# A change to a kernel

A Trainium2 kernel in raw Bass. Each change is traced through the code before it is run; then its result is given, and at the end why.

## The inputs

From the reference program:

~~~python
D_MODEL = 2048
BATCH = 1
SEQ = 256
DEPTH = 1
PLE_DIM = 256
CONV_DIM = 1024
CONV_K = 3
MLSTM_HEADS = 4
MLSTM_HEAD_DIM = 256
MLSTM_DIM = MLSTM_HEADS * MLSTM_HEAD_DIM
MLSTM_CHUNK = 128
MIX_DIM = CONV_DIM + MLSTM_DIM
IN_COLS = 3 * CONV_DIM + 4 * MLSTM_DIM + 2 * MLSTM_HEADS
PEER_HEADS = 8
PEER_N_KEYS = 128
PEER_N_EXPERTS = PEER_N_KEYS * PEER_N_KEYS
PEER_KEY_DIM = 256
PEER_HALF = PEER_KEY_DIM // 2
PEER_TOPK = 16
PEER_TOKEN_BLOCK = 128
EPS = 1e-6
kernel_name = "hybrid_conv_mlstm_peer_block"
_drawn_inputs = setup_inputs
def setup_inputs(seed: int = 0) -> dict:
    key = jax.random.key(seed)
    ks = jax.random.split(key, 17)
    nrm = jax.random.normal
    f32 = jnp.float32
    x = nrm(ks[0], (BATCH, SEQ, D_MODEL), f32)
    p = nrm(ks[1], (DEPTH, BATCH, SEQ, PLE_DIM), f32)
    norm_mix_g = 1.0 + 0.02 * nrm(ks[2], (DEPTH, D_MODEL), f32)
    w_in = nrm(ks[3], (DEPTH, D_MODEL, IN_COLS), f32) * D_MODEL ** -0.5
    conv_w = nrm(ks[4], (DEPTH, CONV_K, CONV_DIM), f32) * CONV_K ** -0.5
    gate_base = jnp.concatenate([jnp.full((DEPTH, MLSTM_HEADS), -2.0, f32),
                                 jnp.broadcast_to(jnp.linspace(3.0, 6.0, MLSTM_HEADS, dtype=f32), (DEPTH, MLSTM_HEADS))], axis=-1)
    mlstm_gate_b = gate_base + 0.1 * nrm(ks[5], (DEPTH, 2 * MLSTM_HEADS), f32)
    mlstm_norm_g = 1.0 + 0.02 * nrm(ks[6], (DEPTH, MLSTM_DIM), f32)
    w_out = nrm(ks[7], (DEPTH, MIX_DIM, D_MODEL), f32) * MIX_DIM ** -0.5
    norm_ffn_g = 1.0 + 0.02 * nrm(ks[8], (DEPTH, D_MODEL), f32)
    peer_wq = nrm(ks[9], (DEPTH, D_MODEL, PEER_HEADS * PEER_KEY_DIM), f32) * D_MODEL ** -0.5
    peer_keys = nrm(ks[10], (DEPTH, PEER_HEADS, 2, PEER_N_KEYS, PEER_HALF), f32) * PEER_HALF ** -0.5
    peer_u = nrm(ks[11], (DEPTH, PEER_N_EXPERTS, D_MODEL), f32) * D_MODEL ** -0.5
    peer_v = nrm(ks[12], (DEPTH, PEER_N_EXPERTS, D_MODEL), f32) * D_MODEL ** -0.5
    norm_ple_g = 1.0 + 0.02 * nrm(ks[13], (DEPTH, D_MODEL), f32)
    ple_w_gate = nrm(ks[14], (DEPTH, D_MODEL, D_MODEL), f32) * D_MODEL ** -0.5
    ple_w_proj = nrm(ks[15], (DEPTH, PLE_DIM, D_MODEL), f32) * PLE_DIM ** -0.5
    norm_final_g = 1.0 + 0.02 * nrm(ks[16], (D_MODEL,), f32)
    return {"x": x, "p": p, "norm_mix_g": norm_mix_g, "w_in": w_in, "conv_w": conv_w,
            "mlstm_gate_b": mlstm_gate_b, "mlstm_norm_g": mlstm_norm_g, "w_out": w_out,
            "norm_ffn_g": norm_ffn_g, "peer_wq": peer_wq, "peer_keys": peer_keys,
            "peer_u": peer_u, "peer_v": peer_v, "norm_ple_g": norm_ple_g,
            "ple_w_gate": ple_w_gate, "ple_w_proj": ple_w_proj, "norm_final_g": norm_final_g}
def setup_inputs(seed=0):
    import zlib
    import numpy as np
    out = dict(_drawn_inputs(seed))
    spreads = {}
    factors = {'mlstm_norm_g': 8.0,
     'norm_ffn_g': 8.0,
     'peer_wq': 7.313,
     'peer_keys': 7.284,
     'peer_u': 8.0,
     'peer_v': 7.266,
     'norm_ple_g': 8.0,
     'norm_final_g': 2.908}
    for name, (base, spread) in spreads.items():
        noise = np.random.default_rng([zlib.crc32(name.encode()), seed]).standard_normal(out[name].shape)
        drawn = base * np.exp(spread * noise) if base else spread * noise
        out[name] = __import__('jax').numpy.asarray(drawn.astype(out[name].dtype))
    for name, factor in factors.items():
        out[name] = (out[name] * factor).astype(out[name].dtype)
    return out
~~~

## The kernel

This version passes the check below. Parts that the changes do not touch are left out, as marked.

~~~python
from contextlib import ExitStack
import concourse.bass as bass
from concourse import mybir
F32 = mybir.dt.float32
F32R = mybir.dt.float32r
U32 = mybir.dt.uint32
ALU = mybir.AluOpType
ACT = mybir.ActivationFunctionType
AX = mybir.AxisListType
P = 128
D = 2048
S = 256
TT = S // P
KT = D // P
KQ = KT // 4
NB = 512
ROUND = 2 * NB
CONV = 1024
TAPS = 3
H, HD = 4, 256
HW = HD + 1
CT = CONV // P
PH, TOPK, NK = 8, 16, 128
CAND = TOPK * TOPK
SLOTS = PH * TOPK
PLE = 256
PT = PLE // P
EPS = 1e-6
FAR = -3.0e38
G = 4
GROUPS = SLOTS // G
RING = 4
# ... lines 33 to 39 stand in the diff
BLOCKS_OUT, BLOCKS_WQ, BLOCKS_PLE = 4, 4, 4
class Count:
    def __init__(self, engine, sem):
        self.engine, self.sem, self.n, self.steps = engine, sem, 0, 0
    def done(self, instruction):
        instruction.then_inc(self.sem, 1)
        self.n, self.steps = self.n + 1, self.steps + 1
    def wait(self):
        self.engine.wait_ge(self.sem, self.n)
# ... lines 49 to 51 left out
def build(nc, x, p, g_mix, w_in, conv_w, gate_b, g_mlstm, w_out, g_ffn, wq, keys, u_tab, v_tab,
          g_ple, w_gate, w_proj, g_final, out):
    ctx = ExitStack()
    with ctx:
        def sb(name, shape, dt=F32):
            return ctx.enter_context(nc.sbuf_tensor(name, shape, dt))
        def sem(name):
            return ctx.enter_context(nc.semaphore(name))
# ... lines 60 to 62 left out
        xn = sb("xn", [P, TT, D])
        xT_hi = sb("xT_hi", [P, KT, S], F32R)
        xT_lo = sb("xT_lo", [P, KT, S], F32R)
        pT = sb("pT", [P, PT, S])
# ... lines 67 to 75 left out
        qT = view(CT * S, "p (c t) -> p c t", t=S)
        kT = view(CT * S, "p (c t) -> p c t", t=S)
# ... lines 78 to 85 left out
        keys_raw = qT.rearrange("p c t -> p (c t)").rearrange("p (a c) -> p a c", c=P)
        p_raw = big[:, CT * S:CT * S + TT * PLE].rearrange("p (a c) -> p a c", a=TT)
# ... lines 88 to 101 stand in the diff
        scT = diag_e
        o_gain = scores1[:, TT * H:2 * TT * H, :].rearrange("p a n -> p (a n)")
        kN = tmp[:, :].rearrange("p (h d) -> p h d", h=H)
# ... lines 105 to 121 stand in the diff
        gates = sb("gates", [P, TT, 2 * H])
        abs_f = sb("abs_f", [P, TT, H])
        exp_f = sb("exp_f", [P, TT, H])
        log_f = sb("log_f", [P, TT, H])
        lf = sb("lf", [P, TT, H])
        bcum = sb("bcum", [P, TT, H])
# ... lines 128 to 131 left out
        mb = sb("mb", [P, 2 * H])
# ... lines 133 to 155 left out
        idx_now = [sb(f"idx_now{i}", [P, G], U32) for i in range(2)]
# ... lines 157 to 159 left out
        ps = [ctx.enter_context(nc.psum_tensor(f"ps{i}", [P, NB], F32)) for i in range(8)]
        x_in = [sem(f"x_in{t}") for t in range(TT)]
        small_in = [sem(f"small_in{i}") for i in range(6)]
        gain_in = [sem(f"gain_in{i}") for i in range(3)]
        final_in = sem("final_in")
        wp_in = sem("wp_in")
        raw_in = [sem(f"raw_in{i}") for i in range(RING)]
        hi_ready = sem("hi_ready")
        lo_ready = sem("lo_ready")
# ... lines 169 to 174 stand in the diff
        xT_a = sem("xT_a")
# ... lines 176 to 181 stand in the diff
        softplus = sem("softplus")
        lf_ready = sem("lf_ready")
        diag_e_ready = sem("diag_e_ready")
        mix_mm = sem("mix_mm")
# ... lines 186 to 198 left out
        yT_mm = sem("yT_mm")
        yT_a = sem("yT_a")
        yT_v = sem("yT_v")
        conv_ready = sem("conv_ready")
        conv_a = sem("conv_a")
        conv_v = sem("conv_v")
# ... lines 205 to 211 stand in the diff
        gate_exp = sem("gate_exp")
        idx_ready = sem("idx_ready")
        gate_c = sem("gate_c")
        u_in = [sem(f"u_in{i}") for i in range(G)]
        v_in = [sem(f"v_in{i}") for i in range(G)]
        u_used = sem("u_used")
        v_used = sem("v_used")
        act_ready = sem("act_ready")
        diag_ready = sem("diag_ready")
        peer_out = sem("peer_out")
        ple_mm = sem("ple_mm")
        sig_out = sem("sig_out")
        ple_used = sem("ple_used")
        ple_added = sem("ple_added")
# ... lines 226 to 228 left out
        dve_c = sem("dve_c")
# ... lines 230 to 244 stand in the diff
                sp.dma_start(raw[slot], src.rearrange("(k p) n -> p k n", p=P)
                             [:, quarter * KQ:(quarter + 1) * KQ, bass.ds(col, NB)]).then_inc(raw_in[slot], 16)
# ... lines 247 to 253 left out
            sp.wait_ge(conv_v, 2)
            sp.dma_start(g_rows, g_ffn.to_broadcast([P, D])).then_inc(gain_in[1], 16)
# ... lines 256 to 268 stand in the diff
                sp.dma_start(out[t * P:(t + 1) * P, :], xn[:, t, :]).then_inc(stored[t], 16)
            for t in range(TT):
                sp.wait_ge(stored[t], 16)
        @block.gpsimd
        def _(pool):
# ... lines 274 to 279 left out
            step.done(pool.memset(expert[:, TT * SLOTS:TT * SLOTS + G], 0))
# ... lines 281 to 291 stand in the diff
            def make_lo(n, slot):
                for part in range(HALVES):
                    buffer = (HALVES * slot + part) % SPLIT
# ... lines 295 to 325 stand in the diff
                for j in range(RING):
                    make_lo(i * RING + j, j)
        @block.tensor
        def _(pe):
# ... lines 330 to 332 left out
            pe.sem_inc(scores_out, 2)
            pe.sem_inc(sig_out, 4)
            pe.sem_inc(ple_used, 4)
# ... lines 336 to 353 stand in the diff
                for j in range(*halves):
                    wait_half(i, block0, j)
                    hi, lo = w_hi[j % SPLIT], w_lo[j % SPLIT]
                    for c in range(4):
                        out_c = ps[2 * b + c // 2][:, c % 2 * S:(c % 2 + 1) * S]
                        for k in range(KH):
                            kk = j * KH + k
                            nc.tensor.matmul(out_c, lo[:, k, c * P:(c + 1) * P], xT_hi[:, kk, :],
                                             start=(kk == 0 and c % 2 == 0), stop=False)
                            nc.tensor.matmul(out_c, hi[:, k, c * P:(c + 1) * P], xT_lo[:, kk, :],
                                             start=False, stop=False)
                            last = nc.tensor.matmul(out_c, hi[:, k, c * P:(c + 1) * P], xT_hi[:, kk, :],
                                                    start=False, stop=(kk == KT - 1 and c % 2 == 1))
                    last.then_inc(half_used, 1)
            def token_block(b, i, block0, order=ORDER_IN):
# ... lines 369 to 376 stand in the diff
                            kk = quarter * KQ + j % HALVES * KH + k
# ... lines 378 to 381 left out
                            last = nc.tensor.matmul(ps[2 * b + t][:, :], xT_hi[:, kk, t * P:(t + 1) * P], hi[:, k, :],
# ... lines 383 to 398 stand in the diff
            pe.wait_ge(small_in[4], 16)
            for t in range(TT):
                for k in range(PT):
# ... lines 402 to 407 stand in the diff
                    pe.wait_ge(setup_v, n)
# ... lines 409 to 428 stand in the diff
                    for d in range(2):
                        last = nc.tensor.matmul(
                            ps[6 + a][:, hh * P:(hh + 1) * P], qT[:, 2 * hh + d, a * P:(a + 1) * P],
# ... lines 432 to 439 stand in the diff
                    token_block(b, i * 2, 4 + b)
# ... lines 441 to 468 left out
            for hh in range(H):
                for d in range(2):
                    last = nc.tensor.matmul(ps[hh][:, 0:HW], qT[:, 2 * hh + d, P:2 * P], state[:, hh, d, :],
# ... lines 472 to 494 stand in the diff
                for t in range(TT):
# ... lines 496 to 508 left out
            pe.sem_inc(v_used, G)
            pe.wait_ge(scores_out, 6)
            for t in range(TT):
# ... lines 512 to 517 stand in the diff
                        for s in range(G):
                            pe.wait_ge(v_in[s], g * 16 + 16)
                            pe.wait_ge(diag_ready, g * G + (s + 1))
                            for n in range(4):
                                last = nc.tensor.matmul(ps[4 * t + n][:, :], v_diag[s],
# ... lines 523 to 529 stand in the diff
                    token_block(b, i * 2, PLE0 + b)
                    pe.wait_ge(ple_used, i * 4 + (2 * b + 2))
                    pe.wait_ge(wp_in, 16)
# ... lines 533 to 537 left out
                    last.then_inc(ple_mm, 1)
# ... lines 539 to 545 stand in the diff
            act.dma_start(o_gain, g_mlstm.to_broadcast([P, CONV])).then_inc(small_in[3], 16)
# ... lines 547 to 562 stand in the diff
                for part in range(HALVES):
                    act.wait_ge(half_used, n * HALVES + (part + 1))
                    nc.scalar.activation(w_hi[(HALVES * slot + part) % SPLIT][:, :, :],
                                         raw[slot][:, part * KH:(part + 1) * KH, :], ACT.Copy).then_inc(hi_ready, 1)
            def hi_quarters(first, last):
                for n in range(first, last):
                    make_hi(n // RING, n, n % RING)
            def hi_blocks(first, last):
                with act.Fori(first, last) as i:
                    for j in range(RING):
# ... lines 573 to 581 stand in the diff
            step.done(nc.scalar.activation(exp_f[:, :, :], abs_f[:, :, :], ACT.Exp, scale=-1.0))
            step.wait()
# ... lines 584 to 615 left out
            hi_blocks(9, 13)
# ... lines 617 to 636 stand in the diff
                    act.wait_ge(scores_mm, m - 1)
                act.wait_ge(half_used, through(WQ0 + m))
                for j in range(2):
                    nc.scalar.activation(q_heads[m % 2][:, 2 * j:2 * j + 2, :].rearrange("p c t -> p (c t)"),
# ... lines 641 to 652 stand in the diff
                at_m = q0 + RING * m + 2
# ... lines 654 to 669 left out
            for t in range(TT):
                if t == 0:
                    with act.Fori(0, UNITS // 2) as i:
                        for par in range(2):
                            g = i * 2 + par
                            act.wait_ge(now_used, g + 1)
                            nc.scalar.activation(scores_now[:, :, :], scores1[:, bass.ds(i * 4 + 2 * par, 2), :],
                                                 ACT.Copy).then_inc(now_ready, 1)
                            group(par, g)
                    gates_of(EARLY, UNITS)
# ... lines 680 to 693 stand in the diff
                    act.wait_ge(ple_added, 2 * (m - 1))
# ... lines 695 to 697 left out
            hi_quarters(q0 + 2, q0 + RING + 2)
# ... lines 699 to 726 stand in the diff
                dve.wait_ge(half_used, through(n))
                for j in range(2):
                    to = dst[:, 4 * b + 2 * j:4 * b + 2 * j + 2, :].rearrange("p c t -> p (c t)")
                    if scale is None:
                        v.tensor_copy(to, ps[2 * b + j][:, :]).then_inc(free_v, 1)
                    else:
# ... lines 733 to 760 stand in the diff
            for a in range(TT):
# ... lines 762 to 772 stand in the diff
                        out=pw[:, a * H + hh, :], in0=ps[4 + a][:, hh * P:(hh + 1) * P],
# ... lines 774 to 798 left out
            for a in range(TT):
                last = v.tensor_tensor(pw[:, a * H:(a + 1) * H, :], ps[6 + a][:, :].rearrange("p (h s) -> p h s", h=H),
# ... lines 801 to 838 left out
            for a in range(TT):
                for hh in range(H):
                    last = v.scalar_tensor_tensor(
# ... lines 842 to 850 left out
            dve.wait_ge(free_v, 4 + 24)
# ... lines 852 to 857 stand in the diff
                dve.wait_ge(free_v, 4 + 2 * (n + 1))
# ... lines 859 to 869 left out
                v.tensor_tensor(conv[:, four, :], conv[:, four, :], bT[:, four, :], ALU.mult).then_inc(conv_ready, 1)
                if b == 0:
# ... lines 872 to 882 stand in the diff
            for n in range(BLOCKS_OUT):
# ... lines 884 to 949 left out
            dve.wait_ge(pool_c, 6)
# ... lines 951 to 963 stand in the diff
                for s in range(G):
                    dve.wait_ge(u_in[s], g * 16 + 16)
                    v.tensor_tensor_reduce(out=u_rows[s], in0=u_rows[s], in1=xn[:, t, :], scale=1.0,
                                           scalar=0.0, op0=ALU.mult, op1=ALU.add,
                                           accum_out=dots[par][:, s:s + 1]).then_inc(u_used, 1)
# ... lines 969 to 976 left out
            for t in range(TT):
                if t == 0:
# ... lines 979 to 993 left out
                    softmax(EARLY, UNITS)
# ... lines 995 to 1002 stand in the diff
                dve.wait_ge(sig_out, 4 + 2 * (n + 1))
# ... lines 1004 to 1031 left out
~~~

## The check

Each version is built for the chip and then run in the instruction-level simulator with its race detector on. The run must end, and the outputs must be finite and agree with the reference within bounds. A version can fail by a data race, a semaphore race, a deadlock, NaN or inf, wrong values, a read of memory that it has not written, or a refusal by the build. The simulator fills memory that was never written with NaN and refuses most reads of bytes that still belong to an earlier tile. The race detector takes semaphore waits and drains, with what follows from them, as order. Queue order serves between TensorE's matmuls and transposes, except in the row-tile case below; on another engine it does not order a compute instruction's write after an earlier compute instruction's read, whatever the distance. It also counts as data races, when nothing orders them, two engines on one PSUM bank and 32-partition quadrant, reads included; two matmuls from different row tiles of one tiling mode into one bank and quadrant; and two Pool instructions in which different Q7 cores both read or both write the same 16 partitions, the cores being counted from each operand's start partition. A wait on an engine's compute instruction covers its earlier compute instructions. Most reads of SBUF or PSUM bytes last written under another tensor's name are refused, padding included.

## Change 1, to the kernel above

~~~diff
--- before.py
+++ after.py
@@ -33,7 +33,7 @@
 KH = KQ // 2
 HALVES = 2
 SPLIT = 4
-EARLY = 6
+EARLY = 4
 UNITS = TT * PH - EARLY
 UNIT_STEPS = 29
 Q_AT, B_AT, GATES_AT = 3072, 0, 7168
@@ -88,14 +88,13 @@
         u_rows = [big[:, i * D:(i + 1) * D] for i in range(G)]
         v_rows = [big[:, (G + i) * D:(G + i + 1) * D] for i in range(G)]
         g_rows = u_rows[0]
-        fin_rows = u_rows[1]
         wp = big[:, 2 * D:2 * D + PT * D].rearrange("p (k n) -> p k n", k=PT)
         q_heads = [v_rows[0][:, i * 4 * S:(i + 1) * 4 * S].rearrange("p (c t) -> p c t", t=S)
                    for i in range(2)]
         sig = [[v_rows[0][:, (2 * b + t) * NB:(2 * b + t + 1) * NB] for t in range(TT)] for b in range(2)]
         scores0 = sb("scores0", [P, 2, 4, NK])
         scores1 = sb("scores1", [P, 2 * UNITS, NK])
-        scores_now = sb("scores_now", [P, 2, NK])
+        ple_rows = scores1[:, 0:D // NK, :].rearrange("p a n -> p (a n)")
         tmp = sb("tmp", [P, 1024])
         pw = scores0[:, :, :, :].rearrange("p a h s -> p (a h) s")
         diag_e = scores1[:, 0:TT * H, :]
@@ -105,17 +104,20 @@
         v_diag = [tmp[:, i * P:(i + 1) * P] for i in range(G)]
         below_top = tmp[:, 512:512 + UNITS * TOPK]
         ident = sb("ident", [P, P])
-        tri = sb("tri", [P, P])
-        last_row = sb("last_row", [P, P])
+        mix_consts = sb("mix_consts", [P, 2, P])
+        tri = mix_consts[:, 0, :]
+        last_row = mix_consts[:, 1, :]
+        scores_now = mix_consts
         mask = sb("mask", [P, P])
         ones = sb("ones", [P, P])
         stack = sb("stack", [TAPS * CT, P])
         cols = sb("cols", [P, TAPS, CT])
-        gw = sb("gw", [P, KT, 2 * H])
-        gw_hi = sb("gw_hi", [P, KT, 2 * H], F32R)
-        gw_lo = sb("gw_lo", [P, KT, 2 * H], F32R)
+        gw = tmp[:, 256:256 + KT * 2 * H].rearrange("p (k n) -> p k n", k=KT)
+        gw_split = sb("gw_split", [P, KT, 2, 2 * H], F32R)
+        gT = tmp[0:4 * H, 0:S]
         gb = sb("gb", [P, 2 * H])
         eps = sb("eps", [P, 1])
+        sq_part = sb("sq_part", [P, TT, 4])
         sq_sum = sb("sq_sum", [P, TT])
         root = sb("root", [P, TT])
         rstd = sb("rstd", [P, TT])
@@ -169,6 +171,8 @@
         half_used = sem("half_used")
         consts = sem("consts")
         free_v = sem("free_v")
+        sq_parts = sem("sq_parts")
+        sum_ready = sem("sum_ready")
         sq_done = sem("sq_done")
         xn_ready = sem("xn_ready")
         tr_mm = sem("tr_mm")
@@ -176,6 +180,9 @@
         xT_v = sem("xT_v")
         gw_a = sem("gw_a")
         gw_v = sem("gw_v")
+        gT_mm = sem("gT_mm")
+        gT_v = sem("gT_v")
+        gates_mm = sem("gates_mm")
         setup_mm = sem("setup_mm")
         setup_v = sem("setup_v")
         abs_ready = sem("abs_ready")
@@ -205,7 +212,6 @@
         q_out = sem("q_out")
         scores_mm = sem("scores_mm")
         scores_out = sem("scores_out")
-        scores_used = sem("scores_used")
         now_ready = sem("now_ready")
         now_used = sem("now_used")
         below_ready = sem("below_ready")
@@ -230,15 +236,18 @@
         pool_c = sem("pool_c")
         passed_v, passed_p, passed_s = sem("passed_v"), sem("passed_p"), sem("passed_s")
         OUT0, WQ0, PLE0 = 14, 18, 22
+        Y_STEPS = (0, 2, 1, 3)
         ORDER_IN, ORDER_OUT = (0, 1, 2, 3), (2, 3, 0, 1)
         def through(n):
             return SPLIT + HALVES * RING * (n + 1)
+        def tr_bank(norm, s):
+            return ps[4 * (s // 4) + s % 4] if norm == 2 else ps[4 + s % 4]
         block = ctx.enter_context(nc.Block())
         @block.sync
         def _(sp):
-            for t in range(TT):
-                sp.dma_start(h[:, t, :], x[t * P:(t + 1) * P, :]).then_inc(x_in[t], 16)
+            sp.dma_start(h[:, 0, :], x[0:P, :]).then_inc(x_in[0], 16)
             sp.dma_start(g_rows, g_mix.to_broadcast([P, D])).then_inc(gain_in[0], 16)
+            sp.dma_start(h[:, 1, :], x[P:2 * P, :]).then_inc(x_in[1], 16)
             def load(slot, n, src, quarter, col):
                 sp.wait_ge(lo_ready, n * HALVES + HALVES)
                 sp.sem_inc(passed_s, 1)
@@ -256,13 +265,13 @@
             stream(wq, 0, BLOCKS_WQ, WQ0)
             for j in range(2):
                 load(j, PLE0 * RING + j, w_gate, j, 0)
-            sp.wait_ge(u_used, G + TT * SLOTS)
-            sp.dma_start(g_rows, g_ple.to_broadcast([P, D])).then_inc(gain_in[2], 16)
-            sp.dma_start(wp, w_proj.rearrange("(k p) n -> p k n", p=P)).then_inc(wp_in, 16)
+            sp.wait_ge(now_used, UNITS + 1)
+            sp.dma_start(ple_rows, g_ple.to_broadcast([P, D])).then_inc(gain_in[2], 16)
             sp.wait_ge(v_used, G + TT * SLOTS)
             for j in range(2, RING):
                 load(j, PLE0 * RING + j, w_gate, j, 0)
-            sp.dma_start(fin_rows, g_final.to_broadcast([P, D])).then_inc(final_in, 16)
+            sp.dma_start(wp, w_proj.rearrange("(k p) n -> p k n", p=P)).then_inc(wp_in, 16)
+            sp.dma_start(g_rows, g_final.to_broadcast([P, D])).then_inc(final_in, 16)
             stream(w_gate, NB, BLOCKS_PLE - 1, PLE0 + 1)
             for t in range(TT):
                 sp.wait_ge(out_ready, t + 1)
@@ -281,11 +290,11 @@
             step.wait()
             pool.affine_select(out=ident[:, :], in_=ident[:, :], compare_op=ALU.not_equal, fill=1.0,
                                base=0, pattern=[[-1, P]], channel_multiplier=1).then_inc(consts, 1)
-            pool.affine_select(out=tri[:, :], in_=ones[:, :], compare_op=ALU.is_ge, fill=0.0,
+            pool.affine_select(out=tri, in_=ones[:, :], compare_op=ALU.is_ge, fill=0.0,
                                base=0, pattern=[[1, P]], channel_multiplier=-1).then_inc(consts, 1)
             pool.affine_select(out=mask[:, :], in_=mask[:, :], compare_op=ALU.is_ge, fill=FAR,
                                base=0, pattern=[[-1, P]], channel_multiplier=1).then_inc(consts, 1)
-            pool.affine_select(out=last_row[:, :], in_=ones[:, :], compare_op=ALU.is_ge, fill=0.0,
+            pool.affine_select(out=last_row, in_=ones[:, :], compare_op=ALU.is_ge, fill=0.0,
                                base=-(P - 1), pattern=[[0, P]], channel_multiplier=1).then_inc(consts, 1)
             pool.iota(iota16[:, :], pattern=[[1, TOPK]], base=0, channel_multiplier=0,
                       allow_small_or_imprecise_dtypes=True).then_inc(consts, 1)
@@ -295,31 +304,39 @@
                     pool.wait_ge(hi_ready, n * HALVES + (part + 1))
                     pool.tensor_tensor(w_lo[buffer][:, :, :], raw[slot][:, part * KH:(part + 1) * KH, :],
                                        w_hi[buffer][:, :, :].bitcast(F32), ALU.subtract).then_inc(lo_ready, 1)
-            with pool.Fori(0, PLE0) as i:
+            def gather_u(par):
+                for s in range(G):
+                    pool.indirect_dma_start(
+                        out=u_rows[s], out_offset=None, in_=u_tab[:, :],
+                        in_offset=bass.IndirectOffsetOnAxis(ap=idx_now[par][:, s:s + 1], axis=0),
+                    ).then_inc(u_in[s], 16)
+            def gather_v(par, g):
+                for s in range(G):
+                    pool.wait_ge(v_used, g * G + (s + 1))
+                    pool.sem_inc(passed_p, 1)
+                    pool.indirect_dma_start(
+                        out=v_rows[s], out_offset=None, in_=v_tab[:, :],
+                        in_offset=bass.IndirectOffsetOnAxis(ap=idx_now[par][:, s:s + 1], axis=0),
+                    ).then_inc(v_in[s], 16)
+            def gather(par, g):
+                pool.wait_ge(idx_ready, g + 1)
+                pool.wait_ge(u_used, g * G + G)
+                pool.sem_inc(passed_p, 1)
+                gather_u(par)
+                gather_v(par, g)
+            with pool.Fori(0, PLE0 - 1) as i:
                 for j in range(RING):
                     make_lo(i * RING + j, j)
-            for j in range(2):
-                make_lo(PLE0 * RING + j, j)
+            pool.wait_ge(idx_ready, 1)
+            gather_u(0)
+            for j in range(RING + 2):
+                make_lo((PLE0 - 1) * RING + j, j % RING)
             pool.wait_ge(lo_ready, HALVES * RING * (PLE0 + 1))
-            for t in range(TT):
-                with pool.Fori(0, GROUPS // 2) as i:
-                    for par in range(2):
-                        g = i * 2 + (t * GROUPS + par)
-                        pool.wait_ge(idx_ready, g + 1)
-                        pool.wait_ge(u_used, g * G + G)
-                        pool.sem_inc(passed_p, 1)
-                        for s in range(G):
-                            pool.indirect_dma_start(
-                                out=u_rows[s], out_offset=None, in_=u_tab[:, :],
-                                in_offset=bass.IndirectOffsetOnAxis(ap=idx_now[par][:, s:s + 1], axis=0),
-                            ).then_inc(u_in[s], 16)
-                        for s in range(G):
-                            pool.wait_ge(v_used, g * G + (s + 1))
-                            pool.sem_inc(passed_p, 1)
-                            pool.indirect_dma_start(
-                                out=v_rows[s], out_offset=None, in_=v_tab[:, :],
-                                in_offset=bass.IndirectOffsetOnAxis(ap=idx_now[par][:, s:s + 1], axis=0),
-                            ).then_inc(v_in[s], 16)
+            gather_v(0, 0)
+            gather(1, 1)
+            with pool.Fori(1, TT * GROUPS // 2) as i:
+                for par in range(2):
+                    gather(par, i * 2 + par)
             for j in range(2, RING):
                 make_lo(PLE0 * RING + j, j)
             with pool.Fori(PLE0 + 1, PLE0 + BLOCKS_PLE) as i:
@@ -336,18 +353,17 @@
             pe.sem_inc(u_used, G)
             pe.sem_inc(now_used, 1)
             pe.wait_ge(consts, 5)
-            def transpose_norm(norm):
-                for s in range(8):
-                    t, q = s // 4, s % 4
-                    if q == 0:
-                        pe.wait_ge(xn_ready, norm * TT + t + 1)
-                    if s >= 4:
-                        pe.wait_ge(xT_v, norm * 8 + s - 3)
-                    for j in range(4):
-                        last = nc.tensor.transpose(ps[4 + q][:, j * P:(j + 1) * P],
-                                                   xn[:, t, (4 * q + j) * P:(4 * q + j + 1) * P], ident[:, :])
-                    last.then_inc(tr_mm, 1)
-                pe.wait_ge(xT_v, norm * 8 + 8)
+            def transpose_norm(norm, tiles=(0, 1)):
+                for t in tiles:
+                    pe.wait_ge(xn_ready, norm * TT + t + 1)
+                    for q in range(4):
+                        s = 4 * t + q
+                        if t and norm != 2:
+                            pe.wait_ge(xT_v, norm * 8 + s - 3)
+                        for j in range(4):
+                            last = nc.tensor.transpose(tr_bank(norm, s)[:, j * P:(j + 1) * P],
+                                                       xn[:, t, (4 * q + j) * P:(4 * q + j + 1) * P], ident[:, :])
+                        last.then_inc(tr_mm, 1)
             def wait_half(i, block0, half):
                 pe.wait_ge(lo_ready, i * (HALVES * RING) + (HALVES * RING * (block0 + 1) + half + 1))
             def channel_block(b, i, block0, halves=(0, HALVES * RING)):
@@ -369,8 +385,11 @@
                 for j in range(HALVES * RING):
                     quarter = order[j // HALVES]
                     wait_half(i, block0, j)
-                    if order == ORDER_OUT and quarter == 0 and j % HALVES == 0:
-                        pe.wait_ge(conv_v, 2)
+                    if order == ORDER_OUT and j % HALVES == 0:
+                        if quarter >= 2:
+                            pe.wait_ge(yT_v, 2 * (quarter - 1))
+                        else:
+                            pe.wait_ge(conv_v, quarter + 1)
                     hi, lo = w_hi[j % SPLIT], w_lo[j % SPLIT]
                     for t in range(TT):
                         for k in range(KH):
@@ -383,16 +402,13 @@
                                                     start=False, stop=(j == HALVES * RING - 1 and k == KH - 1))
                     last.then_inc(half_used, 1)
             transpose_norm(0)
+            pe.wait_ge(xT_v, 8)
             pe.wait_ge(gw_v, 1)
-            for t in range(TT):
-                for k in range(KT):
-                    gates_t = ps[4][:, t * 8:(t + 1) * 8]
-                    nc.tensor.matmul(gates_t, xT_lo[:, k, t * P:(t + 1) * P], gw_hi[:, k, :],
-                                     start=(k == 0 and t == 0), stop=False)
-                    nc.tensor.matmul(gates_t, xT_hi[:, k, t * P:(t + 1) * P], gw_lo[:, k, :], start=False, stop=False)
-                    last = nc.tensor.matmul(gates_t, xT_hi[:, k, t * P:(t + 1) * P], gw_hi[:, k, :],
-                                            start=False, stop=(k == KT - 1 and t == 1))
-            last.then_inc(setup_mm, 1)
+            for k in range(KT):
+                both = gw_split[:, k, :, :].rearrange("p z n -> p (z n)")
+                nc.tensor.matmul(ps[4][0:4 * H, 0:S], both, xT_lo[:, k, :], start=(k == 0), stop=False)
+                last = nc.tensor.matmul(ps[4][0:4 * H, 0:S], both, xT_hi[:, k, :], start=False, stop=(k == KT - 1))
+            last.then_inc(gT_mm, 1)
             pe.wait_ge(small_in[2], 16)
             rows = TAPS * CT
             nc.tensor.transpose(ps[5][:, 0:rows], stack[:, :], ident[0:rows, 0:rows]).then_inc(setup_mm, 1)
@@ -402,6 +418,11 @@
                     last = nc.tensor.transpose(ps[6][:, k * S + t * P:k * S + (t + 1) * P],
                                                p_raw[:, t, k * P:(k + 1) * P], ident[:, :])
             last.then_inc(setup_mm, 1)
+            pe.wait_ge(gT_v, 1)
+            for t in range(TT):
+                last = nc.tensor.transpose(ps[4][:, S + t * 4 * H:S + (t + 1) * 4 * H], gT[:, t * P:(t + 1) * P],
+                                           ident[0:4 * H, 0:4 * H])
+            last.then_inc(gates_mm, 1)
             pe.wait_ge(small_in[5], 16)
             for n, bank in enumerate((7, 5, 6, 7)):
                 if n:
@@ -409,20 +430,14 @@
                 for j in range(4):
                     last = nc.tensor.transpose(ps[bank][:, j * P:(j + 1) * P], keys_raw[:, 4 * n + j, :], ident[:, :])
                 last.then_inc(setup_mm, 1)
-            pe.wait_ge(lf_ready, 1)
-            nc.tensor.matmul(ps[4][:, 256:264], tri[:, :], lf[:, :, :].rearrange("p a h -> p (a h)"),
-                             start=True, stop=True).then_inc(setup_mm, 1)
             with pe.Fori(0, 2) as i:
                 for b in range(2):
                     pe.wait_ge(free_v, i * 4 + (2 * b + 2))
                     channel_block(b, i * 2, b)
-            pe.wait_ge(diag_e_ready, 1)
+            pe.wait_ge(lf_ready, 1)
             pe.wait_ge(setup_v, 6)
-            for a in range(TT):
-                last = nc.tensor.matmul(ps[4 + a][:, :], ones[:, :],
-                                        diag_e[:, a * H:(a + 1) * H, :].rearrange("p h s -> p (h s)"),
-                                        start=True, stop=True)
-            last.then_inc(mix_mm, 1)
+            nc.tensor.matmul(ps[4][:, 384:392], tri, lf[:, :, :].rearrange("p a h -> p (a h)"),
+                             start=True, stop=True).then_inc(setup_mm, 1)
             pe.wait_ge(free_v, 4 + 8)
             for a in range(TT):
                 for hh in range(H):
@@ -432,8 +447,14 @@
                             kT[:, 2 * hh + d, a * P:(a + 1) * P], start=(hh == 0 and d == 0),
                             stop=(hh == H - 1 and d == 1))
             last.then_inc(mix_mm, 1)
+            pe.wait_ge(diag_e_ready, 1)
+            for a in range(TT):
+                last = nc.tensor.matmul(ps[4 + a][:, :], ones[:, :],
+                                        diag_e[:, a * H:(a + 1) * H, :].rearrange("p h s -> p (h s)"),
+                                        start=True, stop=True)
+            last.then_inc(mix_mm, 1)
             pe.wait_ge(mb_ready, 1)
-            nc.tensor.matmul(ps[4][:, 0:2 * H], last_row[:, :], mb[:, :], start=True, stop=True).then_inc(mix_mm, 1)
+            nc.tensor.matmul(ps[4][:, 0:2 * H], last_row, mb[:, :], start=True, stop=True).then_inc(mix_mm, 1)
             with pe.Fori(0, 2) as i:
                 for b in range(2):
                     pe.wait_ge(free_v, i * 4 + (2 * b + 10))
@@ -472,23 +493,26 @@
                                             start=(d == 0), stop=(d == 1))
                 last.then_inc(bank_mm, 1)
             pe.wait_ge(bank_v, 8)
-            with pe.Fori(0, 3) as i:
-                for b in range(2):
-                    pe.wait_ge(free_v, i * 4 + (2 * b + 18))
-                    channel_block(b, i * 2, 8 + b)
+            def rounds(first, last):
+                with pe.Fori(first, last) as i:
+                    for b in range(2):
+                        pe.wait_ge(free_v, i * 4 + (2 * b + 18))
+                        channel_block(b, i * 2, 8 + b)
+            rounds(0, 2)
             pe.wait_ge(y_ready, 1)
-            for s in range(4):
+            for s in Y_STEPS:
                 for j in range(4):
                     c = s % 2 * 4 + j
                     last = nc.tensor.transpose(ps[4 + s][:, j * P:(j + 1) * P],
                                                o_sig[:, s // 2, c * P:(c + 1) * P], ident[:, :])
                 last.then_inc(yT_mm, 1)
-            pe.wait_ge(yT_v, 4)
+            rounds(2, 3)
             with pe.Fori(0, 2) as i:
                 for b in range(2):
                     pe.wait_ge(free_v, i * 4 + (2 * b + 30))
                     token_block(b, i * 2, OUT0 + b, ORDER_OUT)
             transpose_norm(1)
+            pe.wait_ge(xT_v, 2 * 8)
             def scores(b, i):
                 pe.wait_ge(q_out, i * 4 + (2 * b + 2))
                 pe.wait_ge(scores_out, i * 2 + (b + 1))
@@ -512,6 +536,8 @@
                 for n in range(4):
                     nc.tensor.matmul(ps[4 * t + n][:, :], ident[:, :], h[:, t, n * NB:(n + 1) * NB],
                                      start=True, stop=True)
+                if t == 1:
+                    transpose_norm(2, (0,))
                 with pe.Fori(0, GROUPS // 2) as i:
                     for par in range(2):
                         g = i * 2 + (t * GROUPS + par)
@@ -523,7 +549,9 @@
                                                         v_rows[s][:, n * NB:(n + 1) * NB],
                                                         start=False, stop=True, skip_group_check=True)
                             last.then_inc(v_used, 1)
-            transpose_norm(2)
+                if t == 1:
+                    transpose_norm(2, (1,))
+            pe.wait_ge(xT_v, 3 * 8)
             with pe.Fori(0, 2) as i:
                 for b in range(2):
                     pe.wait_ge(sig_out, i * 4 + (2 * b + 2))
@@ -539,7 +567,7 @@
         @block.scalar
         def _(act):
             step = Count(act, act_c)
-            act.dma_start(gw[:, :, :], w_in[:, GATES_AT:GATES_AT + 2 * H].rearrange("(k p) n -> p k n", p=P))\
+            act.dma_start(gw, w_in[:, GATES_AT:GATES_AT + 2 * H].rearrange("(k p) n -> p k n", p=P))\
                 .then_inc(small_in[0], 16)
             act.dma_start(gb[:, :], gate_b.to_broadcast([P, 2 * H])).then_inc(small_in[1], 16)
             act.dma_start(stack[:, :], conv_w.rearrange("j (c p) -> (j c) p", p=P)).then_inc(small_in[2], 16)
@@ -547,16 +575,26 @@
             act.dma_start(p_raw, p.rearrange("(a t) c -> t a c", t=P)).then_inc(small_in[4], 16)
             act.dma_start(keys_raw, keys.rearrange("a n c -> n a c")).then_inc(small_in[5], 16)
             act.wait_ge(pool_c, 6)
-            def mean_square(t):
+            def square(t):
                 step.done(nc.scalar.activation(xn[:, t, :], h[:, t, :], ACT.Square, accum_out=sq_sum[:, t:t + 1]))
                 step.wait()
+            def square_part(t, n):
+                part = slice(n * NB, (n + 1) * NB)
+                nc.scalar.activation(xn[:, t, part], h[:, t, part], ACT.Square,
+                                     accum_out=sq_part[:, t, n:n + 1]).then_inc(sq_parts, 1)
+            def square_blocks(n):
+                for t in range(TT):
+                    square_part(t, n)
+            def mean_root(t, norm):
+                if norm:
+                    act.wait_ge(sum_ready, (norm - 1) * TT + t + 1)
                 nc.scalar.activation(root[:, t:t + 1], sq_sum[:, t:t + 1], ACT.Sqrt, bias=eps[:, :],
                                      scale=1.0 / D).then_inc(sq_done, 1)
-            def transposes_hi(norm):
-                for s in range(8):
+            def transposes_hi(norm, steps=range(8)):
+                for s in steps:
                     act.wait_ge(tr_mm, norm * 8 + s + 1)
                     nc.scalar.activation(xT_hi[:, s % 4 * 4:s % 4 * 4 + 4, s // 4 * P:(s // 4 + 1) * P],
-                                         ps[4 + s % 4][:, :].rearrange("p (k t) -> p k t", k=4), ACT.Copy)\
+                                         tr_bank(norm, s)[:, :].rearrange("p (k t) -> p k t", k=4), ACT.Copy)\
                         .then_inc(xT_a, 1)
             def make_hi(turn, n, slot):
                 act.wait_ge(raw_in[slot], turn * 16 + 16)
@@ -573,9 +611,10 @@
                         make_hi(i, i * RING + j, j)
             for t in range(TT):
                 act.wait_ge(x_in[t], 16)
-                mean_square(t)
+                square(t)
+                mean_root(t, 0)
             act.wait_ge(small_in[0], 16)
-            nc.scalar.activation(gw_hi[:, :, :], gw[:, :, :], ACT.Copy).then_inc(gw_a, 1)
+            nc.scalar.activation(gw_split[:, :, 0, :], gw, ACT.Copy).then_inc(gw_a, 1)
             transposes_hi(0)
             hi_quarters(0, 2)
             act.wait_ge(abs_ready, 1)
@@ -617,20 +656,23 @@
             hi_quarters(13 * RING, 14 * RING)
             act.wait_ge(conv_ready, 1)
             nc.scalar.activation(xT_hi[:, 0:4, :], conv[:, 0:4, :], ACT.Copy).then_inc(conv_a, 1)
-            hi_quarters(14 * RING, 14 * RING + 2)
-            for s in range(4):
-                act.wait_ge(yT_mm, s + 1)
+            hi_quarters(OUT0 * RING, OUT0 * RING + 1)
+            act.wait_ge(half_used, through(OUT0 - 1))
+            for n, s in enumerate(Y_STEPS):
+                act.wait_ge(yT_mm, n + 1)
                 c = CT + s % 2 * 4
                 nc.scalar.activation(xT_hi[:, c:c + 4, s // 2 * P:(s // 2 + 1) * P],
                                      ps[4 + s][:, :].rearrange("p (k t) -> p k t", k=4), ACT.Copy).then_inc(yT_a, 1)
+            hi_quarters(OUT0 * RING + 1, OUT0 * RING + 2)
             act.wait_ge(conv_ready, 2)
             nc.scalar.activation(xT_hi[:, 4:8, :], conv[:, 4:8, :], ACT.Copy).then_inc(conv_a, 1)
-            hi_quarters(14 * RING + 2, 15 * RING)
-            hi_blocks(15, 18)
-            hi_quarters(WQ0 * RING, WQ0 * RING + 2)
-            act.wait_ge(free_v, 4 + 36)
+            for n in range(BLOCKS_OUT):
+                at_n = (OUT0 + n) * RING + 2
+                hi_quarters(at_n, at_n + RING)
+                act.wait_ge(free_v, 4 + 2 * (OUT0 + n + 1))
+                square_blocks(n)
             for t in range(TT):
-                mean_square(t)
+                mean_root(t, 1)
             transposes_hi(1)
             def queries(m):
                 if m >= 2:
@@ -641,12 +683,9 @@
                                          ps[2 * (m % 2) + j][:, :], ACT.Copy).then_inc(q_out, 1)
             def scores(m):
                 act.wait_ge(scores_mm, m + 1)
-                if m == 2:
-                    act.wait_ge(scores_used, 1)
-                late = m == BLOCKS_WQ - 1
-                nc.scalar.activation((scores1[:, 0:4, :] if late else scores0[:, m % 2, :, :])
+                nc.scalar.activation((scores1[:, 4 * m - 8:4 * m - 4, :] if m >= 2 else scores0[:, m, :, :])
                                      .rearrange("p c n -> p (c n)"), ps[4 + 2 * (m % 2)][:, :], ACT.Copy)
-                nc.scalar.activation(scores1[:, 4 * m + 4:4 * m + 8, :].rearrange("p c n -> p (c n)"),
+                nc.scalar.activation(scores1[:, 4 * m + 8:4 * m + 12, :].rearrange("p c n -> p (c n)"),
                                      ps[5 + 2 * (m % 2)][:, :], ACT.Copy).then_inc(scores_out, 1)
             q0 = WQ0 * RING
             for m in (0, 2):
@@ -680,14 +719,11 @@
                 with act.Fori(UNITS // 2 if t == 0 else 0, GROUPS // 2) as i:
                     for par in range(2):
                         group(par, i * 2 + (t * GROUPS + par))
-                act.wait_ge(v_used, G + (t + 1) * SLOTS)
                 for n in range(4):
-                    nc.scalar.activation(h[:, t, n * NB:(n + 1) * NB], ps[4 * t + n][:, :], ACT.Copy)\
-                        .then_inc(peer_out, 1)
-            act.wait_ge(peer_out, 4 * TT)
-            for t in range(TT):
-                mean_square(t)
-            transposes_hi(2)
+                    act.wait_ge(peer_out, 4 * t + n + 1)
+                    square_part(t, n)
+                mean_root(t, 2)
+                transposes_hi(2, range(4 * t, 4 * t + 4))
             def last_gate(m):
                 act.wait_ge(half_used, through(PLE0 + m))
                 if m >= 2:
@@ -699,28 +735,38 @@
             for m in range(BLOCKS_PLE):
                 last_gate(m)
                 hi_quarters(q0 + RING * (m + 1) + 2, min(q0 + RING * (m + 2) + 2, q0 + RING * BLOCKS_PLE))
-            act.wait_ge(ple_added, 2 * BLOCKS_PLE)
+                act.wait_ge(ple_added, 2 * (m + 1))
+                square_blocks(m)
             for t in range(TT):
-                mean_square(t)
+                mean_root(t, 3)
         @block.vector
         def _(dve):
             step = Count(dve, dve_c)
             v = nc.vector
-            def normalise(norm):
-                for t in range(TT):
+            def normalise(norm, tiles=(0, 1)):
+                if norm:
+                    for t in tiles:
+                        if norm == 2:
+                            dve.wait_ge(sq_parts, 2 * TT * 2 + 4 * (t + 1))
+                        else:
+                            dve.wait_ge(sq_parts, (norm - 1) * TT * 4 + 6 + t + 1)
+                        v.tensor_reduce(sq_sum[:, t:t + 1], sq_part[:, t, :], axis=AX.X, op=ALU.add)\
+                            .then_inc(sum_ready, 1)
+                gain = ple_rows if norm == 2 else g_rows
+                for t in tiles:
                     dve.wait_ge(sq_done, norm * TT + t + 1)
                     step.done(v.reciprocal(rstd[:, t:t + 1], root[:, t:t + 1]))
                     step.wait()
                     if t == 0:
                         dve.wait_ge(final_in if norm == 3 else gain_in[norm], 16)
                     v.scalar_tensor_tensor(out=xn[:, t, :], in0=h[:, t, :], scalar=rstd[:, t:t + 1],
-                                           in1=fin_rows if norm == 3 else g_rows, op0=ALU.mult, op1=ALU.mult)\
+                                           in1=gain, op0=ALU.mult, op1=ALU.mult)\
                         .then_inc(out_ready if norm == 3 else xn_ready, 1)
-            def transposes_lo(norm):
-                for s in range(8):
+            def transposes_lo(norm, steps=range(8)):
+                for s in steps:
                     dve.wait_ge(xT_a, norm * 8 + s + 1)
                     to = slice(s % 4 * 4, s % 4 * 4 + 4), slice(s // 4 * P, (s // 4 + 1) * P)
-                    v.tensor_tensor(xT_lo[:, to[0], to[1]], ps[4 + s % 4][:, :].rearrange("p (k t) -> p k t", k=4),
+                    v.tensor_tensor(xT_lo[:, to[0], to[1]], tr_bank(norm, s)[:, :].rearrange("p (k t) -> p k t", k=4),
                                     xT_hi[:, to[0], to[1]].bitcast(F32), ALU.subtract).then_inc(xT_v, 1)
             def empty_channels(dst, n, scale=None):
                 b = n % 2
@@ -733,28 +779,38 @@
                         v.tensor_scalar(to, ps[2 * b + j][:, :], scale, None, ALU.mult).then_inc(free_v, 1)
             normalise(0)
             dve.wait_ge(gw_a, 1)
-            v.tensor_tensor(gw_lo[:, :, :], gw[:, :, :], gw_hi[:, :, :].bitcast(F32), ALU.subtract).then_inc(gw_v, 1)
+            v.tensor_tensor(gw_split[:, :, 1, :], gw, gw_split[:, :, 0, :].bitcast(F32), ALU.subtract)\
+                .then_inc(gw_v, 1)
             transposes_lo(0)
+            dve.wait_ge(gT_mm, 1)
+            v.tensor_copy(gT, ps[4][0:4 * H, 0:S]).then_inc(gT_v, 1)
+            dve.wait_ge(setup_mm, 1)
+            v.tensor_copy(cols[:, :, :].rearrange("p j c -> p (j c)"), ps[5][:, 0:TAPS * CT]).then_inc(setup_v, 1)
+            dve.wait_ge(setup_mm, 2)
+            v.tensor_copy(pT[:, :, :].rearrange("p k t -> p (k t)"), ps[6][:, :]).then_inc(setup_v, 1)
             dve.wait_ge(small_in[1], 16)
-            dve.wait_ge(setup_mm, 1)
-            step.done(v.tensor_tensor(gates[:, :, :], ps[4][:, 0:16].rearrange("p (a n) -> p a n", a=TT),
+            dve.wait_ge(gates_mm, 1)
+            g_parts = ps[4][:, S:S + TT * 4 * H].rearrange("p (a z n) -> p a z n", a=TT, z=2)
+            step.done(v.tensor_tensor(gates[:, :, :], g_parts[:, :, 0, :],
                                       gb[:, :].unsqueeze(1).to_broadcast([P, TT, 2 * H]), ALU.add))
+            step.wait()
+            step.done(v.tensor_tensor(gates[:, :, :], g_parts[:, :, 1, :], gates[:, :, :], ALU.add))
             step.wait()
             v.scalar_tensor_tensor(out=abs_f[:, :, :], in0=gates[:, :, H:2 * H], scalar=-1.0, in1=gates[:, :, H:2 * H],
                                    op0=ALU.mult, op1=ALU.max).then_inc(abs_ready, 1)
-            dve.wait_ge(setup_mm, 2)
-            v.tensor_copy(cols[:, :, :].rearrange("p j c -> p (j c)"), ps[5][:, 0:TAPS * CT]).then_inc(setup_v, 1)
-            dve.wait_ge(setup_mm, 3)
-            v.tensor_copy(pT[:, :, :].rearrange("p k t -> p (k t)"), ps[6][:, :]).then_inc(setup_v, 1)
             for n, bank in enumerate((7, 5, 6, 7)):
-                dve.wait_ge(setup_mm, 4 + n)
+                dve.wait_ge(setup_mm, 3 + n)
                 v.tensor_copy(keysT[:, 4 * n:4 * n + 4, :].rearrange("p a n -> p (a n)"), ps[bank][:, :])\
                     .then_inc(setup_v, 1)
             dve.wait_ge(softplus, 1)
             v.scalar_tensor_tensor(out=lf[:, :, :], in0=gates[:, :, H:2 * H], scalar=0.0, in1=log_f[:, :, :],
                                    op0=ALU.min, op1=ALU.subtract).then_inc(lf_ready, 1)
-            dve.wait_ge(setup_mm, 8)
-            step.done(v.tensor_copy(bcum[:, :, :].rearrange("p a h -> p (a h)"), ps[4][:, 256:264]))
+            for n in range(2):
+                empty_channels(qT, n)
+            for n in range(2, 4):
+                empty_channels(kT, n, scale=HD ** -0.5)
+            dve.wait_ge(setup_mm, 7)
+            step.done(v.tensor_copy(bcum[:, :, :].rearrange("p a h -> p (a h)"), ps[4][:, 384:392]))
             step.wait()
             step.done(v.tensor_tensor(e_in[:, :, :], gates[:, :, 0:H], bcum[:, :, :], ALU.subtract))
             step.wait()
@@ -762,11 +818,7 @@
                 for hh in range(H):
                     last = v.tensor_scalar(diag_e[:, a * H + hh, :], ident[:, :], e_in[:, a, hh:hh + 1], None, ALU.mult)
             last.then_inc(diag_e_ready, 1)
-            for n in range(2):
-                empty_channels(qT, n)
-            for n in range(2, 4):
-                empty_channels(kT, n, scale=HD ** -0.5)
-            dve.wait_ge(mix_mm, 1)
+            dve.wait_ge(mix_mm, 2)
             for a in range(TT):
                 for hh in range(H):
                     step.done(v.scalar_tensor_tensor(
@@ -852,6 +904,12 @@
             for n in range(12, 14):
                 b = n % 2
                 dve.wait_ge(half_used, through(n))
+                if b == 1:
+                    for m, s in enumerate(Y_STEPS):
+                        dve.wait_ge(yT_a, m + 1)
+                        c, to = CT + s % 2 * 4, slice(s // 2 * P, (s // 2 + 1) * P)
+                        v.tensor_tensor(xT_lo[:, c:c + 4, to], ps[4 + s][:, :].rearrange("p (k t) -> p k t", k=4),
+                                        xT_hi[:, c:c + 4, to].bitcast(F32), ALU.subtract).then_inc(yT_v, 1)
                 for j in range(2):
                     zz = zT[:, 4 * b + 2 * j:4 * b + 2 * j + 2, :].rearrange("p c t -> p (c t)")
                     v.tensor_tensor(zz, ps[2 * b + j][:, :], zz, ALU.mult).then_inc(free_v, 1)
@@ -872,11 +930,6 @@
                     dve.wait_ge(conv_a, 1)
                     v.tensor_tensor(xT_lo[:, four, :], conv[:, four, :], xT_hi[:, four, :].bitcast(F32),
                                     ALU.subtract).then_inc(conv_v, 1)
-            for s in range(4):
-                dve.wait_ge(yT_a, s + 1)
-                c, to = CT + s % 2 * 4, slice(s // 2 * P, (s // 2 + 1) * P)
-                v.tensor_tensor(xT_lo[:, c:c + 4, to], ps[4 + s][:, :].rearrange("p (k t) -> p k t", k=4),
-                                xT_hi[:, c:c + 4, to].bitcast(F32), ALU.subtract).then_inc(yT_v, 1)
             dve.wait_ge(conv_a, 2)
             v.tensor_tensor(xT_lo[:, 4:8, :], conv[:, 4:8, :], xT_hi[:, 4:8, :].bitcast(F32), ALU.subtract)\
                 .then_inc(conv_v, 1)
@@ -951,13 +1004,12 @@
             for m in range(EARLY // 2):
                 dve.wait_ge(scores_out, 2 + (m + 1))
                 dve.sem_inc(passed_v, 1)
-                top_experts(2, lambda a, e: scores0[:, m % 2, 2 * a + e, :],
+                top_experts(2, lambda a, e: scores0[:, m, 2 * a + e, :],
                             tmp[:, 0:2 * CAND].rearrange("p (h c) -> p h c", h=2),
                             tmp[:, 2 * CAND:4 * CAND].rearrange("p (h k a) -> p h k a", h=2, k=TOPK),
                             2 * m * TOPK)
                 if m == 0:
                     v.tensor_copy(idx_now[0][:, :], expert[:, 0:G]).then_inc(idx_ready, 1)
-                dve.sem_inc(scores_used, 1)
             softmax(0, EARLY)
             def group(t, par, g):
                 v.tensor_copy(gate_now[par][:, :], gate[:, bass.ds(g * G, G)]).then_inc(gate_c, 1)
@@ -995,8 +1047,12 @@
                 with dve.Fori(UNITS // 2 if t == 0 else 0, GROUPS // 2) as i:
                     for par in range(2):
                         group(t, par, i * 2 + (t * GROUPS + par))
-            normalise(2)
-            transposes_lo(2)
+                dve.wait_ge(v_used, G + (t + 1) * SLOTS)
+                for n in range(4):
+                    v.tensor_copy(h[:, t, n * NB:(n + 1) * NB], ps[4 * t + n][:, :]).then_inc(peer_out, 1)
+                dve.wait_ge(peer_out, 4 * (t + 1))
+                normalise(2, (t,))
+                transposes_lo(2, range(4 * t, 4 * t + 4))
             for n in range(BLOCKS_PLE):
                 b = n % 2
                 dve.wait_ge(ple_mm, n + 1)
~~~

### Trace

1. Hunks in order.
- `EARLY` 6→4, so `UNITS` = 12 and `scores1` is [P,24,128].
- `fin_rows` is removed. `ple_rows` = `scores1` rows 0–15.
- `tri`, `last_row` and `scores_now` share `mix_consts`. `gw` = `tmp[:, 256:384]`, `gT` = `tmp[0:16, 0:256]`. `gw_split` and `sq_part` are new.
- New semaphores: `sq_parts`, `sum_ready`, `gT_mm`, `gT_v`, `gates_mm`. `scores_used` is removed.
- `Y_STEPS` and `tr_bank` are added.
- SP: loads are reordered, `g_ple`→`ple_rows`, `wp` moves later, `g_final`→`g_rows`.
- Pool: `gather_u(0)` moves ahead of six `make_lo`, and the gather loops merge.
- PE: per-tile `transpose_norm`, new `ORDER_OUT` waits, gates through `ps[4][0:16]`, the cumsum matmul and `mix_mm` reordered, y transposes between `rounds`, norm-2 transposes inside the peer loop.
- ACT: partial squares, earlier yT copies, a new `scores` layout, peer copies removed.
- DVE: `normalise` sums parts, gates sum two halves, yT moves earlier, peer evacuation is added.

2. Gates. `both` is [128,16] F32R, the output `ps[4][0:16, 0:256]`. Did the readers of bank 4 finish first? `pe.wait_ge(xT_v, 8)` covers DVE's reads and, through `xT_a`, ACT's. The DVE copy waits `gT_mm`, the transposes into columns 256–287 wait `gT_v`, and `g_parts` waits `gates_mm`. A `gT` row is (z n), so `g_parts[:, :, z, :]` holds x·hi and x·lo; their sum plus `gb` is the gate. Each `tensor_tensor` has one PSUM input. `gw` and `gT` occupy disjoint columns of `tmp`, both written under that name.

3. `setup_mm` now counts: cols 1, pT 2, keys 3–6, cumsum 7. DVE waits 1, 2, `3 + n`, 7, which agree. `setup_v` still counts cols, pT, four keys. For keys n=1 (bank 5) PE needs 1 (cols read), n=2 (bank 6) needs 2, n=3 (bank 7) needs 3. The cumsum into bank 4 waits `lf_ready`, raised after the `g_parts` reads.

4. `mix_mm`: qk raises 1, the `diag_e` matmuls 2, and DVE's bank 4+a reader waits 2. Is there a cycle? DVE empties qT and kT (`free_v` 12), waits `setup_mm` 7, which PE issues right after the channel loop. PE needs `free_v` 12, then `diag_e_ready`, which follows the `bcum` read of bank 4. No cycle, and bank 4 is rewritten after its read. The wait before line 799 is left out; it follows the wait for 2 in DVE order.

5. Do the early yT writes overwrite `xT_hi`/`xT_lo` rows 8–15 while block 13 reads them? ACT has `act.wait_ge(half_used, through(OUT0 - 1))` = `through(13)`. DVE waits `through(13)` and `yT_a`. Both come after block 13. The ring offset is one block: `wait_half` for block n, half j, needs `lo_ready` 8(n+1)+j+1, so presets are 8. ACT's `make_hi(n)` waits `half_used` 2n+1, 2n+2. For n=56 that is 114 ≤ `through(13)` = 116, and block 13's quarters (52–55) are already made. PE's first `token_block` waits `free_v` 30 (block 12), then `yT_v` 2 for quarter 2. `Y_STEPS` 0, 2 are rows 8–11 of both tiles; `yT_v` 4 covers rows 12–15. `make_hi(57)` needs 116. Block 15 waits `free_v` 32, raised after the yT steps. `conv_v` 1 and 2 guard quarters 0 and 1. The lines raising `y_ready` are left out; they precede the n=12 loop, and `free_v` waits of `rounds(0, 2)` reach 24.

6. Norm 1 squares. ACT makes quarters 58–61, waits `free_v` 4+2·15 = 34, squares block 0; n=3 makes 70–73 and waits 40, the old constant `4 + 36`. `make_hi(61)` needs 124 = `through(14)`, and block 14 needs only quarters 56–59. `sq_parts` order is (t0,t1) per block, so t0 ends at 7 and t1 at 8, matching `6 + t + 1`. Norm 2 waits 8+4 = 12 and 16. Norm 3 waits 23 and 24. `sum_ready` runs 1–6 as `mean_root` expects. Writes to `xn` follow norm-0 transposes through `tr_mm`. `sq_part` rewrites follow `sum_ready` waits on ACT.

7. Scores layout. t0 heads 4–7 go to rows 0–7 (m=2: 0:4, m=3: 4:8), t1 to rows 8–23. Twelve units of two rows are read at `i * 4 + 2 * par`, i to 5, last rows 22:24. `scores0` is written for m=0,1 only, so `scores_used` has no use left. `scores_now` overwrites `tri`/`last_row` under one name; PE's reads precede `scores_mm`, which ACT waited on.

8. Early `gather_u(0)`. Pool now stops at `idx_ready` 1 after `make_lo` of quarter 83 (block 20). Does `idx_ready` 1 need block 21? It needs `scores_out` 3, ACT's `scores(0)`. The ACT order at lines 654–669 is left out. With `at_m = q0 + RING * m + 2`, quarters made before `scores(1)`, which comes after `scores(0)`, plausibly reach 81; `make_hi` waits on `raw_in` and `half_used`, and loading quarter n needs `lo_ready` 2n+2, the lo of quarter n−4. Up to quarter 87 can load without Pool. `u_rows[0]` = `g_rows` was read by `normalise(1)`, before `idx_ready` on DVE. The dropped `u_used` wait (4) is PE's preset. `pool.wait_ge(lo_ready, 184)`: 8 + 2·88 = 184, kept before `gather_v(0, 0)`.

9. SP. `now_used` 13 is preset 1 plus 12 units, after ACT's last copy of `scores1`, assuming the left-out increments are one per unit. `wp` (`u_rows[2]`) and `g_rows` load after `v_used` 4+256, which follows the last u reductions through `diag_ready`. `ple_rows` is read after `gain_in[2]`.

10. Norm-2 banks. `tr_bank(2, s)` is bank s. For t=1 PE seeds banks 4–7, then waits `xn_ready` 5 and transposes tile 0 into banks 0–3. DVE's evacuation waited `v_used` 132 and precedes `xn_ready` 5. ACT needs `peer_out` 1–4, DVE needs `sq_parts` 12, ACT needs `sum_ready` 3: no cycle. Tile 1's peer matmuls stay in banks 4–7 while ACT and DVE read banks 0–3, ordered by `xT_a`. Tile 1 transposes wait `xn_ready` 6, after its evacuation. `xT_v` 24 guards the PLE blocks.

11. New `xn` writes by `square_part` for norm 2. DVE's `tensor_tensor_reduce` reads `xn[:, t]`; the last read raises `u_used`, and `peer_out` is a later DVE instruction, which covers it. The `h` write by DVE follows PE's seed read through `v_used`. `square_part(t, n)` reads only the part guarded by `peer_out` 4t+n+1. `normalise(2)` reads `h` after `dve.wait_ge(peer_out, ...)`. It rewrites `xn` after `sq_done`. Norm-3 squares wait `ple_added` 2(m+1), long after the `xn` transposes. `sq_sum` is rewritten by DVE after `sq_done` waits.

12. Space: `scores1` grows 2 KiB, `scores_now` frees 1 KiB, `gw` frees 512 bytes. The net is about 0.5 KiB; the total cannot be formed.

13. The printed counts agree throughout and no certain fault appears. The riskiest new access is the early yT write into `xT_hi` rows 8–15, closed by `act.wait_ge(half_used, through(OUT0 - 1))`. Residual risk lies in Pool's early stop at `idx_ready` and in SBUF space. The forecast is a pass.

Verdict before the run: it passes the check (chance of passing: 66 in 100).

### Result

The version passed the check.

## Why change 1 passed

A near version failed with a data race:

~~~text
PsumBankConflict: PSUM bank conflict (core 0): Activation READ(ps0) and the earlier DVE READ(ps0) both use PSUM bank 0, partitions 0-31, and nothing orders them: the earlier instruction is DVE instruction #1059 and engine Activation is only synchronized with DVE instructions through #1058.
Prior Instruction I-5558 : DVE TensorCopy wait:S[v_used]>=132 out=[dt.float32@h_set:[[4096, 128], [1, 512]]] in=[dt.float32@ps0_set:[[512, 128], [1, 512]]]  update:S[dve_c]++1
[cut]
~~~

From that version to this one:

~~~diff
--- before.py
+++ after.py
@@ -225,4 +225,5 @@
         act_ready = sem("act_ready")
         diag_ready = sem("diag_ready")
+        peer_out = sem("peer_out")
         ple_mm = sem("ple_mm")
         sig_out = sem("sig_out")
@@ -578,10 +579,11 @@
                 step.done(nc.scalar.activation(xn[:, t, :], h[:, t, :], ACT.Square, accum_out=sq_sum[:, t:t + 1]))
                 step.wait()
-            def square_part(t, n, src):
-                nc.scalar.activation(xn[:, t, n * NB:(n + 1) * NB], src, ACT.Square,
+            def square_part(t, n):
+                part = slice(n * NB, (n + 1) * NB)
+                nc.scalar.activation(xn[:, t, part], h[:, t, part], ACT.Square,
                                      accum_out=sq_part[:, t, n:n + 1]).then_inc(sq_parts, 1)
             def square_blocks(n):
                 for t in range(TT):
-                    square_part(t, n, h[:, t, n * NB:(n + 1) * NB])
+                    square_part(t, n)
             def mean_root(t, norm):
                 if norm:
@@ -718,7 +720,7 @@
                     for par in range(2):
                         group(par, i * 2 + (t * GROUPS + par))
-                act.wait_ge(v_used, G + (t + 1) * SLOTS)
                 for n in range(4):
-                    square_part(t, n, ps[4 * t + n][:, :])
+                    act.wait_ge(peer_out, 4 * t + n + 1)
+                    square_part(t, n)
                 mean_root(t, 2)
                 transposes_hi(2, range(4 * t, 4 * t + 4))
@@ -1048,6 +1050,6 @@
                 dve.wait_ge(v_used, G + (t + 1) * SLOTS)
                 for n in range(4):
-                    step.done(v.tensor_copy(h[:, t, n * NB:(n + 1) * NB], ps[4 * t + n][:, :]))
-                step.wait()
+                    v.tensor_copy(h[:, t, n * NB:(n + 1) * NB], ps[4 * t + n][:, :]).then_inc(peer_out, 1)
+                dve.wait_ge(peer_out, 4 * (t + 1))
                 normalise(2, (t,))
                 transposes_lo(2, range(4 * t, 4 * t + 4))
~~~

The most fragile place is the peer evacuation, which this change moves from ACT to DVE while adding norm-2 partial squares on ACT. The deciding rule comes from the Trainium skill, page "PSUM — Partial Sum Buffer": two engines on one bank and quadrant at once collide, reads against reads included, and colliding readers mostly get wrong data. The message agrees with the page.

In the near version ACT ran `square_part(t, n, ps[4 * t + n][:, :])` after only `act.wait_ge(v_used, G + (t + 1) * SLOTS)`. DVE's copy of the same bank waited on the same count, 4 + 128 = 132 for t=0. That wait orders both engines after PE, not after each other. I-5558 is that DVE copy of `ps0` into `h`, and its `dve_c` increment had no wait on ACT.

Here `square_part` reads `h[:, t, part]` in SBUF, so DVE alone reads the peer sums from PSUM. `act.wait_ge(peer_out, 4 * t + n + 1)` orders each square after the copy that writes its part. ACT next reads those banks in `transposes_hi(2, ...)`, after `tr_mm`, which follows `xn_ready` 5 or 6 and so the copies. `xT_a` then keeps DVE behind ACT. Before the change ACT was the sole reader. A chip run: not run.

The trace in hindsight. Step 11 decided it: `square_part` reads only the part of `h` guarded by `peer_out`, with step 10 ordering the banks. It never posed the two-reader bank question, and step 13 ranked the yT write as riskiest instead.

Step 9 is false in "`wp` (`u_rows[2]`)": `wp` spans `2 * D` to `4 * D`, so `u_rows[2]` and `u_rows[3]`. The `v_used` 260 wait covers both.

Steps 4 and 5 rested on left-out waits and `y_ready` lines, step 8 on a guess ("plausibly reach 81"), step 9 on assumed `now_used` increments. The pass settles that Pool's early stop at `idx_ready` does not deadlock in the simulator, and that SBUF space suffices.

To carry over. When PSUM evacuation moves to another engine or a second consumer of a matmul result is added, list every engine that reads each bank: a shared wait on the producer's semaphore does not order two readers against each other. One engine reads the bank and the other reads the SBUF copy after its increment, or one waits on the other.
